# A change to a kernel

A Trainium2 kernel in Tile. Each change is traced through the code before it is run; then its result is given, and at the end why.

## The inputs

From the reference program:

~~~python
D_MODEL = 1024
BATCH = 1
SEQ = 256
DEPTH = 4
N_MIXERS = 4
N_S5 = (DEPTH + 3) // 4
N_GLA = (DEPTH + 2) // 4
N_DIFF = (DEPTH + 1) // 4
N_SSD = DEPTH // 4
EXPAND = 2
D_INNER = EXPAND * D_MODEL
EPS = 1e-6
MEM_LEN = 256
X_HEADS = 4
X_HEAD_DIM = 128
D_X = X_HEADS * X_HEAD_DIM
D_GATE = D_INNER + D_X
S5_GROUP = 16
S5_GROUPS = D_INNER // S5_GROUP
S5_STATE = 64
S5_CHUNK = 64
GLA_HEADS = 4
GLA_DK = D_MODEL // 2 // GLA_HEADS
GLA_DV = D_INNER // GLA_HEADS
GLA_RANK = 16
GLA_TAU = 16.0
GLA_CHUNK = 32
DIFF_HEADS = 16
DIFF_HALF = D_INNER // DIFF_HEADS // 2
DIFF_VDIM = 2 * DIFF_HALF
Q_BLOCK = 128
ROPE_THETA = 10000.0
MAX_POS_OFFSET = 4096
SSD_HEAD_DIM = 64
SSD_HEADS = D_INNER // SSD_HEAD_DIM
SSD_GROUPS = 8
SSD_HPG = SSD_HEADS // SSD_GROUPS
SSD_STATE = 128
SSD_CONV = 4
SSD_CONV_CH = D_INNER + 2 * SSD_GROUPS * SSD_STATE
SSD_CHUNK = 64
S5_IN = D_INNER + D_GATE + D_X
GLA_IN = 2 * GLA_HEADS * GLA_DK + D_INNER + GLA_RANK + D_GATE + D_X
F32 = jnp.float32
~~~

The reference program's inputs, by name, type and shape:

~~~text
x: float32 [1, 256, 1024]
mem: float32 [1, 256, 1024]
positions: int32 [1, 256]
norm_g: float32 [4, 1024]
w_out: float32 [4, 2560, 1024]
mem_norm_g: float32 [1024]
w_mem_kv: float32 [4, 1024, 1024]
xq_g: float32 [4, 128]
xk_g: float32 [4, 128]
s5_w_in: float32 [1, 1024, 5120]
s5_lam_re: float32 [1, 128, 64]
s5_lam_im: float32 [1, 128, 64]
s5_log_step: float32 [1, 128]
s5_b_re: float32 [1, 128, 64, 16]
s5_b_im: float32 [1, 128, 64, 16]
s5_c_re: float32 [1, 128, 16, 64]
s5_c_im: float32 [1, 128, 16, 64]
s5_d: float32 [1, 2048]
s5_w_glu: float32 [1, 2048, 2048]
gla_w_in: float32 [1, 1024, 6160]
gla_w_gk2: float32 [1, 16, 512]
gla_b_gk2: float32 [1, 512]
gla_norm_g: float32 [1, 512]
diff_w_in: float32 [1, 1024, 9216]
diff_q_g: float32 [1, 64]
diff_k_g: float32 [1, 64]
diff_lq1: float32 [1, 64]
diff_lk1: float32 [1, 64]
diff_lq2: float32 [1, 64]
diff_lk2: float32 [1, 64]
diff_subln_g: float32 [1, 128]
ssd_w_in: float32 [1, 1024, 7200]
ssd_conv_w: float32 [1, 4, 4096]
ssd_conv_b: float32 [1, 4096]
ssd_dt_bias: float32 [1, 32]
ssd_a_log: float32 [1, 32]
ssd_d: float32 [1, 32]
ssd_norm_g: float32 [1, 2048]
~~~

## The kernel

This version passes the check below. Parts that the changes do not touch are left out, as marked.

~~~python
import math
from contextlib import ExitStack
from itertools import chain
import concourse.bass as bass
import concourse.tile as tile
from concourse import mybir
from concourse.masks import make_identity
F32 = mybir.dt.float32
F32R = mybir.dt.float32r
I32 = mybir.dt.int32
AF = mybir.ActivationFunctionType
ALU = mybir.AluOpType
AX = mybir.AxisListType
MUL, ADD, SUB = ALU.mult, ALU.add, ALU.subtract
P = 128
DM = 1024
DI = 2048
DX = 512
EPS = 1e-6
PI = 3.1415925
TWO_PI_1 = 6.28125
TWO_PI_2 = 0.0019350051879882812
TWO_PI_3 = 3.0199159819567e-07
MAGIC = 12582912.0
def bc(ap, axis, n):
    v = ap.unsqueeze(axis)
    s = list(v.shape)
    s[axis] = n
    return v.to_broadcast(s)
class Net:
    def __init__(self, ctx, tc, a):
        self.nc, self.tc, self.a, self.ctx = tc.nc, tc, a, ctx
        nc = self.nc
        E = ctx.enter_context
        self.const = E(tc.tile_pool(name="const", bufs=1))
        self.wp = E(tc.tile_pool(name="wp", bufs=1))
        self.bp = E(tc.tile_pool(name="base", bufs=1))
        self.smp = E(tc.tile_pool(name="sm", bufs=3))
        self.psp = E(tc.tile_pool(name="ps", bufs=1, space=bass.MemoryType.PSUM))
# ... lines 40 to 42 left out
        self.ident = self.const.tile([P, P], F32, name="ident")
        make_identity(nc, self.ident)
        self.mhalf = self.const.tile([P, 16], F32, name="mhalf")
# ... lines 46 to 49 left out
    def tick(self, n=1):
        while n and len(self.fill) > self.keep:
            if next(self.fill[0], self) is self:
                self.fill.pop(0)
            else:
                n -= 1
    def drain(self, left=0):
        while len(self.fill) > left:
            for _ in self.fill.pop(0):
                pass
    def name(self, s):
        self.n += 1
        return f"{s}_{self.n}"
    def t4(self, pool, tag, bufs=1, dt=F32):
        return pool.tile([P, 1024], dt, tag=tag, name=self.name(tag), bufs=bufs)
    def pool(self, name, side="left"):
        return self.tc.tile_pool(name=name, bufs=1, side=side, reuse_waits="tile")
    def hT_slot(self, dt=F32R):
        return self.t4(self.bp, "hT", 4, dt).rearrange("p (k t) -> p k t", k=4)
    def sm(self, n, tag, bufs=None):
        return self.smp.tile([P, n], F32, tag=tag, name=self.name(tag), **({} if bufs is None else {"bufs": bufs}))
    def ps(self):
        return self.psp.tile([P, 512], F32, tag="ps", name=self.name("ps"), bufs=3)
    def ps2(self):
        return self.psp.tile([P, 512], F32, tag="ps2", name=self.name("ps2"), bufs=1)
    def acc(self):
        return self.psp.tile([P, 2, 512], F32, tag="acc", name=self.name("acc"), bufs=2)
    def rstd(self, ss, n, cnt):
        nc = self.nc
        v = self.sm(n, f"rv{n}")
        nc.vector.tensor_scalar(v, ss, 1.0 / cnt, EPS, MUL, ADD)
        r = self.sm(n, f"rr{n}")
        nc.gpsimd.tensor_tensor(r, v, self.mhalf[:, :n], ALU.pow)
        return r
    def split(self, src, hi, lo, scale=None):
        nc = self.nc
        if scale is None:
            nc.scalar.copy(hi, src)
            nc.vector.tensor_tensor(lo, src, hi.bitcast(F32), SUB)
        else:
            nc.scalar.activation(hi, src, AF.Copy, scale=scale)
            nc.vector.scalar_tensor_tensor(lo, src, scale, hi.bitcast(F32), MUL, SUB)
    def gains(self, name, parts, queue):
        nc = self.nc
        n = sum(r for _, r in parts)
        t = self.smp.tile([n, P], F32, name=f"{name}n", bufs=1)
        out, i = [], 0
        for v, r in parts:
            queue.dma_start(t[i:i + r, :], v.rearrange("(k p) -> k p", p=P))
            out.append((i, i + r))
            i += r
        ps = self.ps()
        nc.tensor.transpose(ps[:, :n], t, self.ident[:n, :n])
        g = self.const.tile([P, n], F32, name=name)
        nc.vector.tensor_copy(g, ps[:, :n])
        return [g[:, i:j] for i, j in out]
    def all_gains(self):
        a = self.a
        flat = lambda v: v.rearrange("a b -> (a b)")
        self.mem_g, self.s5_d, self.gla_b, self.ssd_g, self.gla_g, self.diff_g, xq, xk = self.gains("gains", [
            (a["mem_norm_g"], 8), (a["s5_d"][0], 16), (a["gla_b_gk2"][0], 4), (a["ssd_norm_g"][0], 16),
            (a["gla_norm_g"][0], 4), (a["diff_subln_g"][0], 1), (flat(a["xq_g"]), 4), (flat(a["xk_g"]), 4)], self.nc.sync)
        for g, f in ((self.gla_g, 0.5), (self.ssd_g, 0.25)):
            self.nc.vector.tensor_scalar(g, g, f, None, MUL)
        self.qsc = self.const.tile([P, 4], F32, name="qsc")
        self.nc.vector.scalar_tensor_tensor(self.qsc, xq, float(P) ** -0.5, xk, MUL, MUL)
    def norm_T(self, xt, g, slot, pool, whole=False):
        nc = self.nc
        ss = self.sm(2, "ss2")
        xn = [self.t4(pool, "xt", 3), self.t4(pool, "xt", 3)]
        nc.scalar.activation(xn[0], xt[0], AF.Square, accum_out=ss[:, 0:1])
        nc.vector.tensor_tensor_reduce(xn[1], xt[1], xt[1], 1.0, 0.0, MUL, ADD, ss[:, 1:2])
        r = self.rstd(ss, 2, DM)
        for t in range(2):
            nc.vector.tensor_scalar(xn[t], xt[t], r[:, t:t + 1], None, MUL)
        out = []
        for half in range(2):
            hi = slot()
            lo = None if whole else slot()
            for kp in range(2):
                ps = self.ps().rearrange("p (k t) -> p k t", k=2)
                for kk in range(2):
                    k = half * 4 + kp * 2 + kk
                    for t in range(2):
                        nc.tensor.transpose(ps[:, kk, t * P:(t + 1) * P], xn[t][:, k * P:(k + 1) * P], self.ident)
                for kk in range(2):
                    k = half * 4 + kp * 2 + kk
                    if whole:
                        nc.scalar.activation(hi[:, kp * 2 + kk, :].rearrange("p (e i J) -> p e J i", e=8, i=4),
                                             ps[:, kk, :].rearrange("p (e J i) -> p e J i", e=8, i=4), AF.Copy,
                                             scale=g[:, k:k + 1])
                        continue
                    self.split(ps[:, kk, :], hi[:, kp * 2 + kk, :], lo[:, kp * 2 + kk, :], g[:, k:k + 1])
            out += [(hi[:, k, :],) if whole else (hi[:, k, :], lo[:, k, :]) for k in range(4)]
        return out
    def norm_x(self, x, i):
        return self.norm_T([x[:, 0, :], x[:, 1, :]], self.norm_g[:, 8 * i:8 * i + 8], self.hT_slot,
                           self.xp)
    def trans_split(self, src, slot, gain=None):
        nc = self.nc
        hi, lo = slot(), slot()
        for kp in range(2):
            ps = (self.ps2() if kp else self.ps()).rearrange("p (k t) -> p k t", k=2)
            for kk in range(2):
                for t in range(2):
                    k = kp * 2 + kk
                    nc.tensor.transpose(ps[:, kk, t * P:(t + 1) * P], src[:, t, k * P:(k + 1) * P], self.ident)
            if gain is not None:
                for kk in range(2):
                    k = kp * 2 + kk
                    self.split(ps[:, kk, :], hi[:, k, :], lo[:, k, :], gain[:, k:k + 1])
            else:
                self.split(ps, hi[:, kp * 2:kp * 2 + 2, :], lo[:, kp * 2:kp * 2 + 2, :])
        return [(hi[:, k, :], lo[:, k, :]) for k in range(4)]
    def weights(self, w, nk, c, exact=True):
        per = max(1, 1024 // c)
        out = []
        for k0 in range(0, nk, per):
            m = min(per, nk - k0)
            raw, hi, lo = (pool.tile([P, 1024], dt, tag=tag, name=self.name(tag), bufs=5 if tag == "raw" else 4) if pool else None
                           for pool, tag, dt in ((self.wp, "raw", F32), (exact and self.wp2, "hi", F32R),
                                                 (exact and self.wp2, "lo", F32R)))
            src = raw[:, :m * c]
            self.nc.sync.dma_start(src.rearrange("p (k c) -> p k c", k=m),
                                   w[k0 * P:(k0 + m) * P].rearrange("(k p) c -> p k c", p=P))
            if exact:
                self.split(src, hi[:, :m * c], lo[:, :m * c])
            out += [tuple(v[:, i * c:(i + 1) * c] for v in ((hi, lo) if exact else (raw,))) for i in range(m)]
        return out
    def open_split(self):
        self.wp2 = self.ctx.enter_context(self.pool("split", "right"))
    def mm3(self, out, s, m, start, stop):
        mm = self.nc.tensor.matmul
        if len(s) == 1:
            mm(out, s[0], m[0], start=start, stop=stop)
        else:
            mm(out, s[0], m[0], start=start, stop=False)
            mm(out, s[0], m[1], start=False, stop=False)
            mm(out, s[1], m[0], start=False, stop=stop)
    def enlist(self, blocks):
        n = len(self.plan)
        self.plan += blocks
        return n
    def block(self, n):
        self.ahead(n + 1)
        return self.ready.pop(n)
    def ahead(self, n):
        while self.loaded <= min(n, len(self.plan) - 1):
            self.ready[self.loaded] = self.weights(*self.plan[self.loaded])
            self.loaded += 1
    def linear(self, *args):
        for _ in self.linear_steps(*args):
            pass
    def linear_steps(self, xT, w, col0, ncols, evac):
        nk = len(xT)
        todo = [(nb, min(512, ncols - nb * 512), k0) for nb in range((ncols + 511) // 512) for k0 in range(0, nk, 4)]
        n0 = self.enlist([(w[k0 * P:(k0 + 4) * P, col0 + nb * 512:col0 + nb * 512 + c], 4, c, len(xT[0]) == 2)
                          for nb, c, k0 in todo])
        def steps():
            for i, (nb, c, k0) in enumerate(todo):
                if k0 == 0:
                    acc = self.acc()
                ws = self.block(n0 + i)
                for k in range(4):
                    for t in range(2):
                        self.mm3(acc[:, t, :c], tuple(v[:, t * P:(t + 1) * P] for v in xT[k0 + k]), ws[k],
                                 k0 + k == 0, k0 + k == nk - 1)
                if k0 + 4 == nk:
                    self.ahead(n0 + i + 2)
                    evac(nb, acc[:, :, :c], c)
                yield
        return steps()
    def out_order(self):
        return [(r, cb) for cb in range(2) for r in (4, 0, 1, 2)] + [(3, 0), (3, 1)]
    def branches(self, moT, brT):
        return lambda r: moT if r == 4 else brT[4 * r:4 * r + 4]
    def out_proj(self, *args):
        for _ in self.out_steps(*args):
            pass
    def out_steps(self, order, parts, w, x, scale=None):
        nc = self.nc
        n0 = self.enlist([(w[r * 512:(r + 1) * 512, cb * 512:(cb + 1) * 512], 4, 512) for r, cb in order])
        def steps():
            accs, todo = {}, [cb for _, cb in order]
            for i, (r, cb) in enumerate(order):
# ... lines 235 to 238 left out
                todo.remove(cb)
                ws = self.block(n0 + i)
                for k, part in enumerate(parts(r)):
                    for t in range(2):
                        self.mm3(acc[:, t, :], tuple(v[:, t * P:(t + 1) * P] for v in part), ws[k], first and k == 0,
                                 k == 3 and cb not in todo)
                if cb not in todo:
                    xs = x[:, :, cb * 512:(cb + 1) * 512]
                    if scale is not None:
                        sc = scale()
                    for t in range(2):
                        if scale is None:
                            nc.vector.tensor_tensor(xs[:, t], acc[:, t, :], xs[:, t], ADD)
                        else:
# ... lines 253 to 255 left out
    def open_mem(self):
        nc, a = self.nc, self.a
        self.xp = self.ctx.enter_context(self.pool("xattn", "right"))
        m = [self.t4(self.xp, "xv"), self.t4(self.xp, "xk")]
        for t in range(2):
            nc.scalar.dma_start(m[t], a["mem"][0, t * P:(t + 1) * P, :])
        self.mem = m
    def norm_mem(self):
        n = iter(range(4))
        slot = lambda: self.xp.tile([P, 4, 256], F32R, name=f"mem{next(n)}")
        self.memT = self.norm_T(self.mem, self.mem_g, slot, self.xp)
    def headnorm(self, src):
        nc = self.nc
        sq = self.t4(self.xp, "xt", 3)
        nc.scalar.activation(sq, src, AF.Square)
        ss = self.sm(8, "ss8")
        nc.vector.tensor_reduce(ss, sq.rearrange("p (h d) -> p h d", d=P), AX.X, ADD)
        r = self.rstd(ss, 8, P)
        v = src.rearrange("p (h d) -> p h d", d=P)
        nc.vector.tensor_tensor(v, v, bc(r, 2, P), MUL)
    def head_T(self, src, out, scale=None):
        nc = self.nc
        v = src.rearrange("p (t h d) -> p t h d", t=2, h=4)
        for hp in range(2):
            ps = self.ps().rearrange("p (h t) -> p h t", h=2)
            for hh in range(2):
                for t in range(2):
                    nc.tensor.transpose(ps[:, hh, t * P:(t + 1) * P], v[:, t, hp * 2 + hh, :], self.ident)
            if scale is None:
                nc.scalar.copy(out[:, hp * 2:hp * 2 + 2, :], ps)
            else:
                nc.scalar.activation(out[:, hp * 2:hp * 2 + 2, :], ps, AF.Copy, scale=scale)
        return out
    def mem_kv(self, i):
        nc = self.nc
        k, v = self.t4(self.xp, "xt", 3), self.t4(self.xp, "xv")
        vv = [k, v]
        def evac(nb, acc, c):
            nc.scalar.copy(vv[nb].rearrange("p (t c) -> p t c", t=2), acc)
        steps = self.linear_steps(self.memT, self.a["w_mem_kv"][i], 0, 1024, evac)
        for _ in range(2):
            next(steps)
        self.headnorm(k)
        next(steps)
        kT = self.head_T(k, self.t4(self.xp, "xk").rearrange("p (h t) -> p h t", h=4))
        hT = self.norm_x(self.x, i) if i else None
        for _ in steps:
            pass
        self.kv = kT, v.rearrange("p (t c) -> p t c", t=2)
        return hT
    def reorder(self, src, *dst):
        return [src.rearrange("p (s i j) -> p s i j", s=8, i=4)] + [
            d.rearrange("p (j i s) -> p s i j", s=8, i=4) for d in dst]
    def xattn(self, i, qx, zx, perm=False):
        nc = self.nc
        kT, v = self.kv
# ... lines 312 to 315 left out
        def scores(t):
# ... lines 317 to 319 left out
            for hp in range(2):
                s = self.ps().rearrange("p (h m) -> p h m", h=2)
                for hh in range(2):
                    h = hp * 2 + hh
                    nc.tensor.matmul(s[:, hh, :], qT[:, h, t * P:(t + 1) * P], kT[:, h, :], start=True, stop=True)
                mx = self.sm(2, "xmx")
                nc.vector.tensor_reduce(mx, s, AX.X, ALU.max, negate=True)
                for hh in range(2):
                    h = hp * 2 + hh
                    nc.scalar.activation(pr[:, h, :], s[:, hh, :], AF.Exp, bias=mx[:, hh:hh + 1],
                                         accum_out=sums[:, h:h + 1])
            nc.vector.reciprocal(rs, sums)
            nc.vector.scalar_tensor_tensor(pr, pr, 0.5, bc(rs, 2, 256), MUL, MUL)
# ... lines 333 to 335 left out
        self.tick()
        prs.append(scores(1))
        pTs = [self.t4(self.xp, "pT"), self.t4(self.xp, "xt", 3)]
        mo = self.t4(self.xp, "xt", 3).rearrange("p (h q) -> p h q", h=4)
        hi = self.t4(self.bp, "xq", 2, F32R).rearrange("p (k t) -> p k t", k=4)
        for hp in range(2):
# ... lines 342 to 349 left out
            self.tick()
            pv = (self.ps2() if hp else self.ps()).rearrange("p (h q) -> p h q", h=2)
            for hh in range(2):
                h = hp * 2 + hh
# ... lines 354 to 367 left out
    def silu2(self, out, z, t=None):
        nc = self.nc
        t = out if t is None else t
        nc.scalar.activation(t, z, AF.Tanh, scale=0.5)
        nc.vector.scalar_tensor_tensor(out, t, 1.0, z, ADD, MUL)
    def qx_zx(self, *args):
        out = []
        for _ in self.qx_zx_steps(out, *args):
            pass
        return out
    def qx_zx_steps(self, out, xT, w, col, silu=True):
        nc = self.nc
        def evac_z(nb, ps):
            if nb == 0:
                out.append(self.t4(self.bp, "xq", 2))
            z = out[1].rearrange("p (h t) -> p h t", h=4)[:, 2 * nb:2 * nb + 2, :]
            if silu:
                self.silu2(z, ps)
            else:
                nc.scalar.copy(z, ps)
        def evac_q(_, acc, c):
            out.append(self.t4(self.bp, "xq", 2))
            nc.scalar.copy(out[-1].rearrange("p (t c) -> p t c", t=2), acc)
        return chain(self.linear_steps(xT, w, col + DX, DX, evac_q),
                     self.linear2_steps(xT, w, col, DX, evac_z, lambda: self.acc()[:, 0, :]))
    def branch_slot(self, p):
        n = iter(range(8))
        return lambda: (self.t4(p, "brT", 4, F32R).rearrange("p (k t) -> p k t", k=4) if next(n) < 4
                        else self.hT_slot())
    def linear2(self, *args):
        for _ in self.linear2_steps(*args):
            pass
    def linear2_steps(self, xT, w, col0, ncols, evac, psum=None):
        nk = len(xT)
        c = 2048 // nk
        n0 = self.enlist([(w[:, col0 + i * c:col0 + i * c + c], nk, c, len(xT[0]) == 2) for i in range(ncols // c)])
        def steps():
            for i in range(ncols // c):
                ws = self.block(n0 + i)
                for b in range(c // P):
                    f = i * c // P + b
                    if f % 2 == 0:
                        ps = (psum or self.ps)().rearrange("p (c t) -> p c t", c=2)
                    for k in range(nk):
                        self.mm3(ps[:, f % 2, :], tuple(v[:, b * P:(b + 1) * P] for v in ws[k]), xT[k], k == 0,
                                 k == nk - 1)
                    if f % 2:
                        evac(f // 2, ps)
                yield
        return steps()
    def s5_tables(self, p, tp):
# ... lines 419 to 428 left out
        ps = self.ps().rearrange("p (n g) -> p n g", g=64)
# ... lines 430 to 432 left out
        def T(nm):
            i = next(cnt)
            return t1[:, 64 * i:64 * i + 64]
# ... lines 436 to 438 left out
        V = nc.vector
# ... lines 440 to 446 left out
        nc.scalar.activation(cs, r, AF.Sin, scale=0.5)
        V.tensor_tensor(cs, cs, cs, MUL)
        V.tensor_scalar(cs, cs, -2.0, 1.0, MUL, ADD)
        pw = tp.tile([P, 2, 4, 64], F32, name="s5pw")
        pwc = tp.tile([P, 2, 4, 64], F32, name="s5pwc")
        pwb = tp.tile([P, 2, 4, 64], F32, name="s5pwb")
        lp = p.tile([P, 2, 10, 64], F32, name="s5lp")
# ... lines 454 to 464 left out
        co = tp.tile([P, 2, 64], F32, name="s5co")
# ... lines 466 to 474 left out
        def cmul(o, x, y, m):
            t = [tmp[:, i, :m, :] if m else tmp[:, i, 0, :] for i in range(4)]
            V.tensor_tensor(t[0], x[0], y[0], MUL)
            V.tensor_tensor(t[1], x[1], y[1], MUL)
            V.tensor_tensor(o[0], t[0], t[1], SUB)
            V.tensor_tensor(t[2], x[0], y[1], MUL)
            V.tensor_tensor(t[3], x[1], y[0], MUL)
            V.tensor_tensor(o[1], t[2], t[3], ADD)
# ... lines 483 to 500 left out
        i32 = p.tile([P, 32], F32, name="i32")
# ... lines 502 to 505 left out
        for i, (t, n) in enumerate(((pwc, 4), (pwb, 4), (lp[:, :, 0:1, :], 16), (lp[:, :, 7:10, :], 16))):
            t2 = p.tile([P, 2, t.shape[2], 64 // n, 2, n], F32, name=f"s5tw{i}")
# ... lines 508 to 512 left out
    def s5_unit(self, ub, V, p, tab, fix, gT):
# ... lines 514 to 518 left out
        t_ = lambda shape, tag, bufs=1: p.tile(shape, F32, tag=tag, name=self.name(tag), bufs=bufs)
# ... lines 520 to 543 left out
        def scaled(dst, src, tb, k, conj):
            sv = bc(src.rearrange("p c g h -> p (c g) h"), 2, 4)
            w1, w2 = (t_([P, 2, 4, 4, 16], f"q{i}") for i in range(2))
            for i, t in enumerate((w1, w2)):
                pw = tb[:, i, :, k].rearrange("p e c g -> p (c g) e")
                vec.tensor_tensor(t.rearrange("p c g e h -> p (c g) e h"), sv, bc(pw, 3, 16), MUL)
            vec.tensor_tensor(dst[:, 0], w1[:, 0], w2[:, 1], SUB)
            if conj:
                vec.scalar_tensor_tensor(dst[:, 1], w1[:, 1], -1.0, w2[:, 0], MUL, SUB)
            else:
                vec.tensor_tensor(dst[:, 1], w1[:, 1], w2[:, 0], ADD)
        E = Es[ub % 2]
# ... lines 556 to 598 left out
        at = lambda i: i // 2 + 4 * (i % 2)
        def step(dst, src, f, n):
            prod = t_([P, 2, 2, 16, 8], "sa")[:, :, :, :, :n]
            sv, f = src.rearrange("p c g n -> p (c g) n"), f.rearrange("p x c g -> p x (c g)")
            vec.tensor_tensor(prod.rearrange("p x c g n -> p x (c g) n"), bc(sv, 1, 2), bc(f, 3, n), MUL)
            vec.tensor_tensor(dst, dst, prod[:, 0], ADD)
            vec.tensor_tensor(dst[:, 0], dst[:, 0], prod[:, 1, 1], SUB)
            vec.tensor_tensor(dst[:, 1], dst[:, 1], prod[:, 1, 0], ADD)
# ... lines 607 to 637 left out
    def open_x(self):
        nc, a = self.nc, self.a
        xp = self.ctx.enter_context(self.pool("x", "right"))
        self.x = xp.tile([P, 2, DM], F32, name="x")
        nc.scalar.dma_start(self.x, a["x"][0].rearrange("(t p) d -> p t d", p=P))
    def layer0(self):
        nc, tc, a = self.nc, self.tc, self.a
        w = a["s5_w_in"][0]
        with self.pool("l0") as lp_:
            gTs = [lp_.tile([P, 4, 256], F32, tag="brT", name=f"gT{i}", bufs=4) for i in range(4)]
            gT = [gTs[k // 4][:, k % 4, :] for k in range(16)]
            with self.pool("s5t") as pt:
                with self.pool("l0a", "right") as p0:
                    xp = [p0.tile([P, DM], F32, name=f"xp{h}") for h in range(2)]
# ... lines 652 to 658 left out
                with self.pool("s5") as p:
                    bpad = p.tile([P, 2, 16, 32], F32, name="bpad")
                    cps = [p.tile([P, 2, 4, 4, 32], F32, name=f"cp{i}") for i in (4, 5, 6, 7)]
                    tms = [p.tile([P, 16, P], F32, name="tm1")]
                    Es = [p.tile([P, 2, 16, 64], F32, name=f"E{i}") for i in range(2)]
                    for _ in range(2):
                        self.t4(p, "V", 2)
                    cps = [p.tile([P, 2, 4, 4, 32], F32, name=f"cp{i}") for i in range(4)] + cps
                    tms.insert(0, p.tile([P, 16, P], F32, name="tm0"))
                    bpps = [p.tile([P, 2, 4, 4, 32], F32, name=f"bpp{i}") for i in range(2)]
# ... lines 669 to 672 left out
                    def evac_u(nb, acc, c):
                        Vs.append(self.t4(p, "V", 2).rearrange("p (h g j) -> p h g j", h=2, j=32))
                        for h in range(2):
                            nc.vector.transpose(Vs[-1][:, h].rearrange("p g j -> p (g j)"), acc[:, h, :])
                    def keep_z(nb, ps):
                        nc.scalar.copy(zs[nb // 2][:, 2 * (nb % 2):2 * (nb % 2) + 2, :], ps)
# ... lines 679 to 695 left out
            with self.pool("l0b") as p:
                hs = []
                for k in range(2):
                    hi = self.t4(self.xp, "xt", 3, F32R).rearrange("p (k t) -> p k t", k=4) if k else p.tile(
# ... lines 700 to 711 left out
                for k in range(4):
                    hi, lo = (p.tile([P, 4, 256], F32R, name=f"g{n}{k}") for n in ("hi", "lo"))
                    self.split(gTs[k], hi, lo)
                    gp += [(hi[:, i, :], lo[:, i, :]) for i in range(4)]
                zs += [p.tile([P, 4, 256], F32, name=f"z{k}") for k in range(2)]
                zT = lambda nb: zs[nb // 2][:, 2 * (nb % 2):2 * (nb % 2) + 2, :]
                def gate(nb, z):
                    th = p.tile([P, 2, 256], F32, tag="th", name=self.name("th"), bufs=1)
                    nc.scalar.activation(th, z, AF.Tanh, scale=0.5)
                    nc.vector.scalar_tensor_tensor(zT(nb), th, 1.0, z, ADD, MUL)
                    nc.vector.scalar_tensor_tensor(zT(nb), zT(nb), 0.25, gTs[nb // 2][:, 2 * (nb % 2):2 * (nb % 2) + 2, :],
                                                   MUL, MUL)
                for _ in z2:
                    pass
                for nb in range(4):
                    gate(nb, zT(nb))
                slot = self.branch_slot(lp_)
                brT, cur = [], []
                def evac_glu(nb, ps):
                    th = p.tile([P, 2, 256], F32, tag="th", name=self.name("th"), bufs=1)
                    nc.scalar.activation(th, ps, AF.Tanh, scale=0.5)
                    br = zT(nb)
                    nc.vector.scalar_tensor_tensor(br, th, 1.0, br, ADD, MUL)
                    if nb % 2 == 0:
                        cur[:] = [slot(), slot()]
                    hi, lo = (c[:, 2 * (nb % 2):2 * (nb % 2) + 2, :] for c in cur)
                    for k in range(2):
                        self.split(*self.reorder(br[:, k, :], hi[:, k, :], lo[:, k, :]))
                    brT.extend((hi[:, i, :], lo[:, i, :]) for i in range(2))
                self.norm_mem()
                self.mem_kv(0)
                self.silu2(zx, zx, self.t4(self.xp, "xt", 3))
                self.fill = [self.linear2_steps(gp, a["s5_w_glu"][0], 0, DI, evac_glu)]
                moT = self.xattn(0, qx, zx, True)
                self.drain()
                self.out_proj(self.out_order(), self.branches(moT, brT), a["w_out"][0], self.x)
    def level_masks(self, p):
        nc = self.nc
        mask = p.tile([P, 6, 32], F32, name="lmask")
        for i, m in enumerate((16, 8, 4, 2, 1)):
            full = p.tile([P, P], F32, tag="lfull", name=self.name("lfull"), bufs=2)
# ... lines 753 to 757 left out
            nc.gpsimd.affine_select(up, up, [[2 * m, nb], [0, m]], ALU.is_ge, 0.0, base=m - 1, channel_multiplier=-1)
            for j in range(4):
                sl = slice(32 * j, 32 * j + 32)
                nc.vector.tensor_copy(mask[sl, i, :], full[sl, sl])
        for j in range(4):
            sl = slice(32 * j, 32 * j + 32)
            nc.vector.tensor_copy(mask[sl, 5, :], self.ident[sl, sl])
        return mask
    def layer1(self):
        nc, tc, a = self.nc, self.tc, self.a
        V = nc.vector
        w = a["gla_w_in"][0]
        hT = self.mem_kv(1)
        with self.pool("gla") as p:
            t4 = lambda nm, bufs=1: p.tile([P, 1024], F32, tag=nm, name=self.name(nm), bufs=bufs)
            ht = lambda t: t.rearrange("p (h t) -> p h t", h=4)
            mask = self.level_masks(p)
            att0 = p.tile([P, 4, 256], F32, name="att0")
            att1 = p.tile([P, 4, P], F32, name="att1")
            nc.gpsimd.memset(att0, 0.0)
            nc.gpsimd.memset(att1, 0.0)
            bT = self.gla_b
            w2 = p.tile([16, 512], F32, name="gw2")
            nc.gpsimd.dma_start(w2, a["gla_w_gk2"][0])
            ws = self.weights(w[:, 3072:3088], 8, 16)
            ps = self.ps()
            for k in range(8):
                self.mm3(ps[:16, :256], ws[k], hT[k], k == 0, k == 7)
            gk = p.tile([16, 256], F32, name="gk")
            nc.scalar.copy(gk, ps[:16, :256])
            m_, e_, u_, b_ = t4("qe0"), t4("d", 2), t4("d", 2), t4("b")
            for hp in range(2):
                ps = self.ps().rearrange("p (h t) -> p h t", h=2)
                for hh in range(2):
                    h = hp * 2 + hh
                    nc.tensor.matmul(ps[:, hh, :], w2[:, h * P:(h + 1) * P], gk, start=True, stop=True)
                for hh in range(2):
                    h = hp * 2 + hh
                    V.tensor_scalar(ht(m_)[:, h, :], ps[:, hh, :], bT[:, h:h + 1], 0.0, ADD, ALU.min)
                    nc.scalar.activation(ht(e_)[:, h, :], ps[:, hh, :], AF.Abs, bias=bT[:, h:h + 1])
            nc.scalar.activation(e_, e_, AF.Exp, scale=-1.0)
            V.tensor_scalar(u_, e_, 1.0, None, ADD)
            V.scalar_tensor_tensor(e_, u_, -1.0, e_, ADD, SUB)
            nc.scalar.activation(u_, u_, AF.Ln)
            V.tensor_tensor(u_, u_, e_, SUB)
            for h in range(4):
                V.tensor_tensor_scan(ht(b_)[:, h, :], ht(m_)[:, h, :], ht(u_)[:, h, :], 0.0, ADD, SUB)
            qF, kF = t4("qF"), t4("kF")
            def evac_qk(nb, ps):
                t, i = (qF, nb) if nb < 2 else (kF, nb - 2)
                nc.scalar.activation(ht(t)[:, 2 * i:2 * i + 2, :], ps, AF.Copy,
                                     scale=float(P) ** -0.5 if nb < 2 else 1.0)
            self.linear2(hT, w, 0, 1024, evac_qk)
            v2 = lambda t: t.rearrange("p (t c) -> p t c", t=2)
            slot = self.branch_slot(p)
            brT, vz, xs, pend = [], [], [], []
            def evac_v(_, acc, c):
                vz.append(t4("v", 2))
                nc.scalar.copy(v2(vz[-1]), acc)
            def evac_z(_, acc, c):
                vz.append(t4("z", 2))
                self.silu2(v2(vz[-1]), acc)
            def proj(h):
                return chain(self.linear_steps(hT, w, 1024 + h * 512, 512, evac_v),
                             self.linear_steps(hT, w, 3088 + h * 512, 512, evac_z))
            self.fill = [proj(0), proj(1), self.qx_zx_steps(xs, hT, w, 5136), proj(2), proj(3)]
            self.fill.append(self.out_steps(self.out_order(), lambda r: self.branches(moT, brT)(r), a["w_out"][1], self.x))
            self.keep = 4
            cacc = p.tile([P, 8, 32], F32, name="cacc")
# ... lines 827 to 829 left out
            for li, m in enumerate((128, 64, 32, 16, 8, 4, 2, 1, 0)):
                if m:
# ... lines 832 to 836 left out
                    nc.scalar.activation(d, d, AF.Abs)
                    nc.scalar.activation(d, d, AF.Exp, scale=-1.0 / 16.0)
                    V.tensor_tensor(blk(qe)[:, :, m:], blk(qF)[:, :, m:], blk(d)[:, :, m:], MUL)
                    V.tensor_tensor(blk(ke)[:, :, :m], blk(kF)[:, :, :m], blk(d)[:, :, :m], MUL)
                else:
                    qe, ke = qF, kF
                self.tick()
                qh, kh = ht(qe), ht(ke)
                ps = self.ps()
                if m == 128:
                    for h in range(4):
                        nc.tensor.matmul(ps[:, h * P:(h + 1) * P], kh[:, h, :P], qh[:, h, P:], start=True, stop=True)
                    nc.scalar.copy(att0[:, :, P:], ps.rearrange("p (h t) -> p h t", h=4))
                elif m == 64:
                    for tl in range(2):
                        for h in range(4):
                            c0 = (tl * 4 + h) * 64
                            nc.tensor.matmul(ps[:64, c0:c0 + 64], kh[:, h, tl * P:tl * P + 64],
                                             qh[:, h, tl * P + 64:tl * P + P], start=True, stop=True)
                        nc.scalar.copy((att0, att1)[tl][:64, :, 64:P],
                                       ps[:64, tl * 256:tl * 256 + 256].rearrange("p (h t) -> p h t", h=4))
                elif m == 32:
                    for j in range(2):
                        for tl in range(2):
                            for h in range(4):
                                c0 = (tl * 4 + h) * 32
                                s0 = tl * P + 64 * j
                                nc.tensor.matmul(ps[64 * j:64 * j + 32, c0:c0 + 32], kh[:, h, s0:s0 + 32],
                                                 qh[:, h, s0 + 32:s0 + 64], start=True, stop=True)
                    for j in range(2):
                        for tl in range(2):
                            nc.scalar.copy(
                                (att0, att1)[tl][64 * j:64 * j + 32, :, 64 * j + 32:64 * j + 64],
                                ps[64 * j:64 * j + 32, tl * P:tl * P + P].rearrange("p (h t) -> p h t", h=4))
                else:
                    for tl in range(2):
                        for h in range(4):
                            for j in range(4):
                                c0 = (tl * 4 + h) * 32
                                s0 = tl * P + 32 * j
                                nc.tensor.matmul(ps[32 * j:32 * j + 32, c0:c0 + 32], kh[:, h, s0:s0 + 32],
                                                 qh[:, h, s0:s0 + 32], start=True, stop=True)
                    pv = ps[:, :256].rearrange("p (b t) -> p b t", b=8)
                    mk = bc(mask[:, li - 3, :], 1, 8)
                    if m == 16:
                        V.tensor_tensor(cacc, pv, mk, MUL)
                    else:
                        ct = p.tile([P, 8, 32], F32, tag="ct", name=self.name("ct"), bufs=2)
                        V.tensor_tensor(ct, pv, mk, MUL)
                        V.tensor_tensor(cacc, cacc, ct, ADD)
            cv = cacc.rearrange("p (l h) t -> p l h t", l=2)
            for j in range(4):
                sl = slice(32 * j, 32 * j + 32)
                nc.scalar.copy(att0[sl, :, sl], cv[sl, 0])
                nc.vector.tensor_copy(att1[sl, :, sl], cv[sl, 1])
            def output(h):
                vh, G = v2(vz[2 * h]), v2(vz[2 * h + 1])
                ss = self.sm(2, "ss2")
                o = self.acc()
                for t in range(2):
                    nc.tensor.matmul(o[:, t, :], att0[:, h, t * P:(t + 1) * P], vh[:, 0, :], start=True, stop=t == 0)
                    if t:
                        nc.tensor.matmul(o[:, t, :], att1[:, h, :], vh[:, 1, :], start=False, stop=True)
                    jk = t4("d", 2)[:, :512]
                    nc.scalar.activation(jk, o[:, t, :], AF.Square, accum_out=ss[:, t:t + 1])
                r = self.rstd(ss, 2, 512)
                for t in range(2):
                    V.scalar_tensor_tensor(G[:, t, :], o[:, t, :], r[:, t:t + 1], G[:, t, :], MUL, MUL)
                return G
            self.drain(4)
            self.keep = 1
            self.tick(2)
            g = output(0)
            self.tick()
            brT.extend(self.trans_split(g, slot, gain=self.gla_g))
            g = output(1)
            self.tick()
            brT.extend(self.trans_split(g, slot, gain=self.gla_g))
            self.drain(3)
            moT = self.xattn(1, xs[0], xs[1])
# ... lines 917 to 926 left out
    def reduce_angle(self, ang, n, r):
        V = self.nc.vector
        V.tensor_scalar(n, ang, 1.0 / (2.0 * math.pi), MAGIC, MUL, ADD)
        V.tensor_scalar(n, n, MAGIC, None, SUB)
        V.scalar_tensor_tensor(r, n, -TWO_PI_1, ang, MUL, ADD)
        V.scalar_tensor_tensor(r, n, -TWO_PI_2, r, MUL, ADD)
        V.scalar_tensor_tensor(r, n, -TWO_PI_3, r, MUL, ADD)
        V.tensor_scalar(r, r, PI, -PI, ALU.min, ALU.max)
    def rope_tables(self, p, t0):
        nc, a = self.nc, self.a
        V = nc.vector
        pi = p.tile([P, 2], I32, name="posi")
        nc.gpsimd.dma_start(pi, a["positions"][0].rearrange("(t p) -> p t", p=P))
        pf = p.tile([P, 2], F32, name="posf")
# ... lines 941 to 944 left out
        T = lambda i: t0[:, 64 * i:64 * i + 64].rearrange("p (t i) -> p t i", t=2)
# ... lines 946 to 949 left out
        nc.scalar.activation(sn, T(2), AF.Sin)
        nc.scalar.activation(cs, T(2), AF.Sin, scale=0.5)
        V.tensor_tensor(cs, cs, cs, MUL)
        V.tensor_scalar(cs, cs, -2.0, 1.0, MUL, ADD)
        gb = t0[:, 320:448].rearrange("p (n h i) -> p n h i", n=2, h=2)
        out = []
        for i, (nm, sc) in enumerate((("diff_q_g", 0.125), ("diff_k_g", 1.0))):
# ... lines 957 to 959 left out
            C = p.tile([P, 2, 2, 32], F32, name=f"rC{i}")
            S = p.tile([P, 2, 2, 32], F32, name=f"rS{i}")
            V.tensor_tensor(C, bc(gb[:, i], 1, 2), bc(cs, 2, 2), MUL)
            V.tensor_tensor(S[:, :, 1, :], bc(gb[:, i, 0], 1, 2), sn, MUL)
            V.scalar_tensor_tensor(S[:, :, 0, :], bc(gb[:, i, 1], 1, 2), -1.0, sn, MUL, MUL)
            out.append((C, S))
        return out
    def layer2(self):
        nc, tc, a = self.nc, self.tc, self.a
        V = nc.vector
        w = a["diff_w_in"][0]
        lam_init = 0.8 - 0.6 * math.exp(-0.3 * 2)
        hT = self.mem_kv(2)
        with self.pool("diff") as p:
# ... lines 974 to 979 left out
            le = p.tile([P, 4], F32, name="le")
# ... lines 981 to 985 left out
            sg = p.tile([P, 4], F32, name="sg")
            V.tensor_scalar(sg, self.diff_g.to_broadcast([P, 4]), 0.5 * (1.0 - lam_init), None, MUL)
            mask = p.tile([P, 256], F32, name="cmask")
            nc.gpsimd.memset(mask, 0.0)
            nc.gpsimd.affine_select(mask[:, P:], mask[:, P:], [[-1, P]], ALU.is_ge, -1e30, base=0, channel_multiplier=1)
            t4 = lambda nm, bufs=1: p.tile([P, 1024], F32, tag=nm, name=self.name(nm), bufs=bufs)
            v2 = lambda t: t.rearrange("p (t c) -> p t c", t=2)
            def qk(nb, col0, C, S, out):
                return self.linear_steps(hT, w, col0 + nb * 512, 512, lambda _, acc, c: rotated(acc, C, S, out, col0 == 0))
            def rotated(acc, C, S, out, query):
# ... lines 996 to 1004 left out
                if query:
                    rq = p.tile([P, 16], F32, tag="rq", name=self.name("rq"), bufs=2)
# ... lines 1007 to 1019 left out
            def turned(o, out):
                T = t4("qkT", 4).rearrange("p (h t) -> p h t", h=4)
                for hp in range(2):
                    ps = self.ps().rearrange("p (h t) -> p h t", h=2)
                    for hh in range(2):
                        for t in range(2):
                            h = hp * 2 + hh
                            nc.tensor.transpose(ps[:, hh, t * P:(t + 1) * P], v2(o)[:, t, h * P:(h + 1) * P], self.ident)
                    nc.scalar.copy(T[:, 2 * hp:2 * hp + 2, :], ps)
                out.append(T)
# ... lines 1030 to 1032 left out
                def evac_v(_, acc, c):
                    out.append(t4("v", 2))
                    nc.scalar.copy(v2(out[-1]), acc)
                def evac_z(_, acc, c):
                    out.append(t4("z", 2))
                    self.silu2(v2(out[-1]), acc)
                def z_steps(steps):
                    next(steps)
                    later.pop()()
                    yield
                    yield from steps
# ... lines 1044 to 1046 left out
            def attend(rq, qT, vv, kT, zz, waits=range(8)):
                sums = [self.sm(4, "dsm"), self.sm(4, "dsm")]
                outs = {}
                def scores(t, h):
# ... lines 1051 to 1053 left out
                    pr = p.tile([P, 2, 256], F32, tag="pr", name=self.name("pr"), bufs=3)
# ... lines 1055 to 1069 left out
                def output(t, h, pr):
                    nk = P * (t + 1)
                    if h == 0:
                        outs[t] = self.ps2()
                    o = outs[t]
                    tp = self.ps()
                    for kb in range(t + 1):
                        nc.tensor.transpose(tp[:, kb * P:(kb + 1) * P], pr[:, 0, kb * P:(kb + 1) * P], self.ident)
                    wT = p.tile([P, 256], F32, tag="wT", name=self.name("wT"), bufs=2)
                    nc.scalar.copy(wT[:, :nk], tp[:, :nk])
                    for kb in range(t + 1):
                        nc.tensor.matmul(o[:, h * P:(h + 1) * P], wT[:, kb * P:(kb + 1) * P],
                                         v2(vv)[:, kb, h * P:(h + 1) * P], start=kb == 0, stop=kb == t)
                    if h < 3:
                        return
                    V.reciprocal(sums[t], sums[t])
                    sq = t4("sq")
                    os_ = sq[:, 512:]
                    nc.scalar.copy(os_, o)
                    nc.scalar.activation(sq[:, :512], os_, AF.Square)
                    ss = self.sm(4, "ss4")
                    V.tensor_reduce(ss, sq[:, :512].rearrange("p (h d) -> p h d", d=P), AX.X, ADD)
                    V.tensor_tensor(ss, ss, sums[t], MUL)
                    V.tensor_tensor(ss, ss, sums[t], MUL)
                    r = self.rstd(ss, 4, P)
                    V.tensor_tensor(r, r, sums[t], MUL)
                    for h in range(4):
                        sl = slice(h * P, (h + 1) * P)
                        V.scalar_tensor_tensor(v2(zz)[:, t, sl], os_[:, sl], r[:, h:h + 1], v2(zz)[:, t, sl], MUL, MUL)
# ... lines 1099 to 1129 left out
    def layer3(self):
        nc, tc, a = self.nc, self.tc, self.a
        V = nc.vector
        w = a["ssd_w_in"][0]
        v2 = lambda t: t.rearrange("p (t c) -> p t c", t=2)
        hT = self.mem_kv(3)
        with self.pool("ssd") as p:
            T = lambda shape, tag, bufs=1, dt=F32: p.tile(shape, dt, tag=tag, name=self.name(tag), bufs=bufs)
# ... lines 1138 to 1175 left out
            def evac_dt(_, acc, c):
                V.tensor_tensor(dt, acc, bc(pb[:, 0], 1, 2), ADD)
# ... lines 1178 to 1191 left out
                def evac(_, ps):
                    o = T([P, 2, 256], tag, bufs)
                    for c in range(2):
                        b = col0 // P + c
                        nc.scalar.activation(o[:, c, :], ps[:, c, :], AF.Identity, bias=cw[:, 4, b:b + 1],
                                             scale=cw[:, 3, b:b + 1])
                        for j in range(1, 4):
                            V.scalar_tensor_tensor(o[:, c, j:], ps[:, c, :256 - j], cw[:, 3 - j, b:b + 1], o[:, c, j:],
                                                   MUL, ADD)
                    self.silu2(o, o, T([P, 2, 256], "th"))
                    out.append(o)
# ... lines 1203 to 1206 left out
            def proj(gp, out):
                def evac_z(nb, ps):
                    if nb == 0:
                        out.append(T([P, 4, 256], "z", 2))
                    self.silu2(out[-1][:, 2 * nb:2 * nb + 2, :], ps)
                return chain(conv(2048 + gp * 256, "bm", 2, out), conv(3072 + gp * 256, "cm", 2, out),
                             *(conv((2 * gp + i) * 256, "xf", 4, out) for i in range(2)),
                             self.linear2_steps(hT, w, 4128 + gp * 512, 512, evac_z, lambda: self.acc()[:, 0, :]))
            def scan(gp, bm, cm, xf0, xf1, zz):
# ... lines 1216 to 1248 left out
                def output(b, ms):
                    gi, bi, blk = b // 2, b % 2, gp * 4 + b
                    for s0, c0, o0 in ((0, 0, 0), (1, 256, P)):
                        for j in range(2):
                            ch = slice(b * P + 64 * j, b * P + 64 * j + 64)
                            nc.tensor.matmul(y[64 * j:64 * j + 64, b, o0:], xt[:, s0, ch], ms[j][:, c0:c0 + 256 - o0],
                                             start=s0 == 0, stop=s0 == 1)
                    o = xf[gi][:, bi, :]
                    V.scalar_tensor_tensor(o, o, df[:, blk:blk + 1], y[:, b, :], MUL, ADD)
                    V.tensor_tensor(zz[:, b, :], o, zz[:, b, :], MUL)
                def finish():
                    hi, lo = slot(), slot()
                    for b in range(4):
                        self.split(zz[:, b, :], hi[:, b, :], lo[:, b, :], gn[:, gp * 4 + b:gp * 4 + b + 1])
                    brT.extend((hi[:, b, :], lo[:, b, :]) for b in range(4))
                def squares():
                    ps = self.ps()
                    for h in range(2):
                        sq = T([P, 2, 256], "jk")
                        nc.scalar.activation(sq, zz[:, 2 * h:2 * h + 2, :], AF.Square)
                        for b in range(2):
                            c0 = 64 * h + 32 * b
                            nc.tensor.matmul(ps[c0:c0 + 32, :256], ones[:, :32], sq[:, b, :], start=True, stop=True)
                    if gp == 0:
                        V.tensor_copy(ssa, ps[:, :256])
                    else:
                        V.tensor_tensor(ssa, ssa, ps[:, :256], ADD)
# ... lines 1276 to 1286 left out
                (pend.append if gp == 2 else lambda f: f())(finish)
            def scale():
                if not sc:
                    ps = self.ps()
                    for t in range(2):
                        nc.tensor.matmul(ps[:, t:t + 1], ssa[:, t * P:(t + 1) * P], part32, start=True, stop=True)
                    ss = self.sm(2, "ss2")
                    V.tensor_copy(ss, ps[:, :2])
                    sc.append(self.rstd(ss, 2, 16 * DI))
                return sc[0]
# ... lines 1297 to 1350 left out
_INS = ['x', 'mem', 'positions', 'norm_g', 'w_out', 'mem_norm_g', 'w_mem_kv', 'xq_g', 'xk_g',
# ... lines 1352 to 1355 left out
def kernel(**inputs):
# ... lines 1357 to 1361 left out
    for name in _INS:
        v = np.ascontiguousarray(inputs[name])
        arrays[f"in_{name}_dram"] = v
        args[name] = nc.dram_tensor(f"in_{name}_dram", v.shape, mybir.dt.from_np(v.dtype), kind="ExternalInput").ap()
    out = nc.dram_tensor("out_0_dram", (1, 256, DM), F32, kind="ExternalOutput").ap()
# ... lines 1367 to 1371 left out
~~~

## The check

Each version is built for the chip and then run in the instruction-level simulator with its race detector on. The run must end, and the outputs must be finite and agree with the reference within bounds. A version can fail by a data race, a semaphore race, a deadlock, NaN or inf, wrong values, a read of memory that it has not written, or a refusal by the build. The simulator fills memory that was never written with NaN and refuses most reads of bytes that still belong to an earlier tile. Tile gives a tile its slot at its first write; tiles of one tag take their slots in the order in which the code first writes them, while other ready work may be reordered; a deadlock over slots is found when the kernel is built.

## Change 1, to the kernel above

~~~diff
--- before.py
+++ after.py
@@ -127,7 +127,7 @@
             hi = slot()
             lo = None if whole else slot()
             for kp in range(2):
-                ps = self.ps().rearrange("p (k t) -> p k t", k=2)
+                ps = (self.ps2() if kp and half else self.ps()).rearrange("p (k t) -> p k t", k=2)
                 for kk in range(2):
                     k = half * 4 + kp * 2 + kk
                     for t in range(2):
@@ -286,13 +286,15 @@
             else:
                 nc.scalar.activation(out[:, hp * 2:hp * 2 + 2, :], ps, AF.Copy, scale=scale)
         return out
-    def mem_kv(self, i):
+    def mem_kv(self, i, then=None):
         nc = self.nc
         k, v = self.t4(self.xp, "xt", 3), self.t4(self.xp, "xv")
         vv = [k, v]
         def evac(nb, acc, c):
             nc.scalar.copy(vv[nb].rearrange("p (t c) -> p t c", t=2), acc)
         steps = self.linear_steps(self.memT, self.a["w_mem_kv"][i], 0, 1024, evac)
+        if then:
+            then()
         for _ in range(2):
             next(steps)
         self.headnorm(k)
@@ -767,7 +769,10 @@
         nc, tc, a = self.nc, self.tc, self.a
         V = nc.vector
         w = a["gla_w_in"][0]
-        hT = self.mem_kv(1)
+        hT = [(None, None)] * 8
+        qk = []
+        hT[:] = self.mem_kv(1, lambda: qk.append(self.linear2_steps(hT, w, 0, 1024, lambda nb, ps: evac_qk(nb, ps))))
+        qk = qk[0]
         with self.pool("gla") as p:
             t4 = lambda nm, bufs=1: p.tile([P, 1024], F32, tag=nm, name=self.name(nm), bufs=bufs)
             ht = lambda t: t.rearrange("p (h t) -> p h t", h=4)
@@ -785,6 +790,12 @@
                 self.mm3(ps[:16, :256], ws[k], hT[k], k == 0, k == 7)
             gk = p.tile([16, 256], F32, name="gk")
             nc.scalar.copy(gk, ps[:16, :256])
+            qF, kF = t4("qF"), t4("kF")
+            def evac_qk(nb, ps):
+                t, i = (qF, nb) if nb < 2 else (kF, nb - 2)
+                nc.scalar.activation(ht(t)[:, 2 * i:2 * i + 2, :], ps, AF.Copy,
+                                     scale=float(P) ** -0.5 if nb < 2 else 1.0)
+            next(qk)
             m_, e_, u_, b_ = t4("qe0"), t4("d", 2), t4("d", 2), t4("b")
             for hp in range(2):
                 ps = self.ps().rearrange("p (h t) -> p h t", h=2)
@@ -802,12 +813,8 @@
             V.tensor_tensor(u_, u_, e_, SUB)
             for h in range(4):
                 V.tensor_tensor_scan(ht(b_)[:, h, :], ht(m_)[:, h, :], ht(u_)[:, h, :], 0.0, ADD, SUB)
-            qF, kF = t4("qF"), t4("kF")
-            def evac_qk(nb, ps):
-                t, i = (qF, nb) if nb < 2 else (kF, nb - 2)
-                nc.scalar.activation(ht(t)[:, 2 * i:2 * i + 2, :], ps, AF.Copy,
-                                     scale=float(P) ** -0.5 if nb < 2 else 1.0)
-            self.linear2(hT, w, 0, 1024, evac_qk)
+            for _ in qk:
+                pass
             v2 = lambda t: t.rearrange("p (t c) -> p t c", t=2)
             slot = self.branch_slot(p)
             brT, vz, xs, pend = [], [], [], []
@@ -892,16 +899,16 @@
             def output(h):
                 vh, G = v2(vz[2 * h]), v2(vz[2 * h + 1])
                 ss = self.sm(2, "ss2")
-                o = self.acc()
+                o = [self.ps(), self.ps()]
                 for t in range(2):
-                    nc.tensor.matmul(o[:, t, :], att0[:, h, t * P:(t + 1) * P], vh[:, 0, :], start=True, stop=t == 0)
+                    nc.tensor.matmul(o[t], att0[:, h, t * P:(t + 1) * P], vh[:, 0, :], start=True, stop=t == 0)
                     if t:
-                        nc.tensor.matmul(o[:, t, :], att1[:, h, :], vh[:, 1, :], start=False, stop=True)
+                        nc.tensor.matmul(o[t], att1[:, h, :], vh[:, 1, :], start=False, stop=True)
                     jk = t4("d", 2)[:, :512]
-                    nc.scalar.activation(jk, o[:, t, :], AF.Square, accum_out=ss[:, t:t + 1])
+                    nc.scalar.activation(jk, o[t], AF.Square, accum_out=ss[:, t:t + 1])
                 r = self.rstd(ss, 2, 512)
                 for t in range(2):
-                    V.scalar_tensor_tensor(G[:, t, :], o[:, t, :], r[:, t:t + 1], G[:, t, :], MUL, MUL)
+                    V.scalar_tensor_tensor(G[:, t, :], o[t], r[:, t:t + 1], G[:, t, :], MUL, MUL)
                 return G
             self.drain(4)
             self.keep = 1
~~~

### Trace

1. The diff, hunk by hunk.
 - `norm_T`: for `half == 1, kp == 1`, the transposes go to tag "ps2" (one bank) in place of "ps" (three banks).
 - `mem_kv`: gains `then`, called after its `linear_steps` has enlisted and before any step runs.
 - `layer1` head: `hT` becomes a placeholder list of 8 pairs. The qk projection is enlisted through `then`, and `hT[:]` is filled afterwards.
 - `layer1` middle: `qF`, `kF` and `evac_qk` move up, and `next(qk)` runs after the gk copy.
 - `layer1` later: `self.linear2(...)` is replaced by exhausting `qk`.
 - `output(h)`: `o` becomes two "ps" tiles in place of one "acc" tile.

2. `norm_T` banks. PSUM tags are "ps" 3 × 1, "ps2" 1, and "acc" 2 × 2 banks, so 8 in total and unchanged. For half 0 the tiles are ps, ps; for half 1 they are ps, ps2. Each holds `[P, 2, 256]` fp32, which is 2 KiB and one bank. The four transposes into a tile are followed by `activation` or `split` reads that release it. Nothing in `norm_T` holds the ps2 tile past its evacuation. This closes.

3. Python names. The right side of `hT[:] = self.mem_kv(1, lambda: ...)` runs first, with `hT` already bound to the placeholder list. `linear2_steps` keeps that same list as `xT`. It reads `nk = len(xT)` = 8, and `len(xT[0]) == 2` is true for `(None, None)`, so `exact` is True. The slice assignment fills the same object with the 8 pairs that `norm_x` returns, since i = 1. `steps()` is a generator and reads `xT[k]` only at `next(qk)`. `evac_qk` is looked up inside a lambda at evacuation, after its `def`. No placeholder reaches a matmul.

4. Plan indices. Call the first mem_kv block N. `todo` for 1024 columns and nk = 8 is (nb 0, k0 0), (0, 4), (1, 0), (1, 4), which gives blocks N..N+3. `then()` enlists `c = 2048 // 8 = 256` and 1024 // 256 = 4 more, giving N+4..N+7. The last plan index is now N+7 while mem_kv runs. Before the change it was N+3, which capped `ahead`.

5. Tiles per block. A mem_kv block is (4, 512): `per = 1024 // 512 = 2`, so two raw, two hi and two lo tiles. A qk block is (8, 256): `per = 4`, again two of each. Tags "hi" and "lo" have 4 slots and "raw" has 5 (`bufs=5 if tag == "raw" else 4`). Hence two exact blocks fill hi and lo completely.

6. mem_kv's steps run by hand.
 - i = 0: `block(N)` loads N and N+1. hi holds 4 tiles.
 - i = 1: `block(N+1)` calls `ahead(N+2)`, whose tiles take the slots of N. After the matmuls, `self.ahead(n0 + i + 2)` is `ahead(N+3)`, taking the slots of N+1.
 - i = 2: `block(N+2)` has nothing left to load up to N+3.
 - i = 3 (the final `for _ in steps`): `block(N+3)` calls `ahead(N+4)`, so qk block 0 is loaded into N+2's slots. N+2's matmuls are already written in the code. After this step's matmuls, `ahead(N+5)` loads qk block 1 into N+3's slots.
 Each replacement waits on matmuls earlier in the code, so mem_kv itself can finish. At its return hi and lo hold qk0a, qk0b, qk1a, qk1b, none of them read yet.

7. Next in `layer1`: `ws = self.weights(w[:, 3072:3088], 8, 16)`. This call bypasses the plan. `per = 64` and m = 8, so it makes one raw, one hi and one lo tile. Raw has 5 slots and is freed by the splits, so the DMA has room. The hi tile is first written by `nc.scalar.copy(hi, src)` in `split` and is the fifth after the four of step 6. It needs qk0a's slot, and lo likewise.

8. When is qk0a released? Its readers are the matmuls of the first trip of `qk`: `self.mm3(ps[:, f % 2, :], ... ws[k]), xT[k], ...)` for k = 0..3, b = 0 and 1. These are emitted by `next(qk)`, written after the gk matmuls and after `nc.scalar.copy(gk, ps[:16, :256])`.

9. Could those matmuls be scheduled ahead of the gk ones and so free the slot? Their weights and hT are ready. Their output is `(psum or self.ps)()` with `psum=None`, so a "ps" tile. The gk output is also `self.ps()`, written by `self.mm3(ps[:16, :256], ws[k], hT[k], ...)`. Tiles of one tag are first written in code order, so the gk ps tile must be first written before the qk ps tile. A free ps bank does not help, because the order is fixed by tag.

10. The cycle:
 - the gk `split` write of hi waits for the release of qk0a;
 - that release waits for qk block 0's matmuls;
 - those wait for their ps tile to take its turn after the gk ps tile;
 - the gk ps tile's first write is the gk matmul, which reads the gk hi tile.
 No other slot can serve: qk0b has its readers in the same ps tile, and qk1a and qk1b are read in the second trip, which is later still. Hi slots would also go in tag order.

11. Check against the passing version: there `ahead` inside mem_kv was clamped at N+3 by `len(self.plan) - 1`. N+2 and N+3 were already consumed when the gk weights asked for a slot, and the qk blocks were enlisted only after the gk matmuls. The early enlisting is therefore what removes the free slot.

12. `next(qk)` and the moved tiles. `block(N+4)` calls `ahead(N+5)`, already loaded. The first trip evacuates f = 0, 1 into `qF[:, 0:2, :]`, with `qF` allocated above it. Later trips write qF's second half and then kF, as before. Tags "qF" and "kF" are single and their sizes unchanged.

13. `output(h)`. Two "ps" tiles of `[P, 512]` are held until the two final `scalar_tensor_tensor` reads. No ps tile is opened between them inside `output`, and three slots exist. Per tile t = 1, start is on the att0 matmul and False on the att1 one, each in its own bank, so no foreign `first_mm` clears bits. VectorE takes one PSUM input, `o[t]`, within the one-PSUM-tensor limit that the Trainium skill's "PSUM — Partial Sum Buffer" page gives. This closes.

14. Weighing. The one fault found is the slot cycle over "hi"/"lo" and "ps" at the start of layer 1. It depends on fixed counts (4 slots, 4 unread tiles, a fifth requested) and on tag order, so no reordering escapes it. The left-out lines of `layer0` and `xattn` do not enter, because mem_kv, `weights`, `ahead` and this part of `layer1` are printed in full. The forecast is that scheduling finds no instruction able to proceed and the build reports a deadlock.

Verdict before the run: it deadlocks (chance of passing: 4 in 100).

### Result

The version deadlocked.

~~~text
DeadlockException: Deadlock detected!
Tile hi_701_5147 (needed by I-5150, InstTensorCopy from kernel.py::87) is waiting for a slot of tag 'hi' of pool 'split' (bufs=4); all of that tag's slots are held by hi_684_5039, hi_687_5045, hi_690_5075, hi_693_5081.
Tile raw_732_5444 (needed by I-5447, InstDMACopy from kernel.py::173) is waiting for a slot of tag 'raw' of pool 'wp' (bufs=5); all of that tag's slots are held by raw_700_5146, raw_713_5258, raw_716_5264, raw_720_5320, raw_723_5326.
If the tiles on a line above must be live at the same time, raise bufs= for their tag or give some of them another tag.
  line 1374, in kernel: with tile.TileContext(nc) as tc, ExitStack() as ctx:
~~~

## Trying a fix

Step 10 found this cycle: gk's `hi_701_5147` waits on `hi_684`, `hi_687`, `hi_690` and `hi_693`; `raw_732` is backlog behind `raw_700`. The gk block must enter the plan before the qk blocks, which keeps the early qk load and needs no extra slots.

~~~diff
--- before.py
+++ after.py
@@ -772,6 +772,9 @@
         hT = [(None, None)] * 8
         qk = []
-        hT[:] = self.mem_kv(1, lambda: qk.append(self.linear2_steps(hT, w, 0, 1024, lambda nb, ps: evac_qk(nb, ps))))
-        qk = qk[0]
+        def early():
+            qk.append(self.enlist([(w[:, 3072:3088], 8, 16)]))
+            qk.append(self.linear2_steps(hT, w, 0, 1024, lambda nb, ps: evac_qk(nb, ps)))
+        hT[:] = self.mem_kv(1, early)
+        n_gk, qk = qk
         with self.pool("gla") as p:
             t4 = lambda nm, bufs=1: p.tile([P, 1024], F32, tag=nm, name=self.name(nm), bufs=bufs)
@@ -785,5 +788,5 @@
             w2 = p.tile([16, 512], F32, name="gw2")
             nc.gpsimd.dma_start(w2, a["gla_w_gk2"][0])
-            ws = self.weights(w[:, 3072:3088], 8, 16)
+            ws = self.block(n_gk)
             ps = self.ps()
             for k in range(8):
~~~

The last mem_kv step now loads gk and qk block 0: three of four hi and lo slots. The gk matmuls need neither qk data nor a later ps tile. `next(qk)` then loads block 1 into the fourth slot and gk's slot, whose readers are written earlier. The remaining risk is a second fault hidden by the first, in the moved `qF` and `kF` or the two ps tiles of `output`; both counts close. Chance of passing: 90 in 100.

The patched version passed the check.

The run confirms that the slot cycle is gone and that no second fault stood behind it in the check; the patched version was not run on a chip. The patch cures the fault. It gives up part of the early load: q/k block 1 is now fetched at `next(qk)`. "must enter the plan before" is too strong: `next(qk)` placed before the direct `self.weights` call would also free a slot, though no run tested that.

## Why change 1 failed

The deciding rule, that tiles of one tag are first written in code order, comes from the stated check. It puts the q/k "ps" tile behind the gate's, so the matmuls that would free a "hi" slot cannot run before the gate matmuls. Before the change, `linear2` enlisted the q/k blocks only after the gate matmuls, so the cap `len(self.plan) - 1` stopped `ahead` at the last K/V block.

On a chip. The build stops while the instructions are being ordered, so no program exists and nothing reaches a chip.

The trace in hindsight. The forecast was right. Steps 4 to 10 decided it, with steps 6 and 7 giving the count, and these steps hold. The "ps" order in step 9 follows from the stated tag rule; the message does not name that tag. Step 14 rightly sets the left-out lines aside. The patched version keeps the `norm_T`, `output` and moved `qF`/`kF` edits and passed with them together, which bears out steps 2, 12 and 13 for this check; no run tested one of them alone. The trace named no second fault, and the run showed none.

To carry over. When work is enlisted earlier in a shared prefetch plan, count the unread tiles the look-ahead can load before the next direct `weights` call. If they leave too few slots for that call, check that the readers that free them need not wait for what the call loads, whether directly or through another tag's order.
